# A change to a kernel

A Trainium2 kernel in Tile for eight cores. Each change is traced through the code before it is run; then its result is given, and at the end why.

## The inputs

From the reference program:

~~~python
D_MODEL = 1024
BATCH = 1
SEQ = 1024
DEPTH = 1
RET_HEADS = 4
RET_DK = 128
RET_DV = 128
RET_CHUNK = 128
RET_FWD_DECAY_OFFSET = 5.0
RET_BWD_DECAY_OFFSET = 5.5
RET_THETA_BASE = 10000.0
DIFF_HEADS = 4
DIFF_DH = 64
DIFF_DV = 2 * DIFF_DH
Q_BLOCK = 128
N_BUCKETS = 32
MAX_DISTANCE = 128
N_EXPERTS = 16
EXPERT_FF = 1024
CAPACITY_FACTOR = 2
NORM_EPS = 1e-6
RET_QK_W = RET_HEADS * RET_DK
RET_V_W = RET_HEADS * RET_DV
DIFF_QK_W = DIFF_HEADS * DIFF_DH
DIFF_V_W = DIFF_HEADS * DIFF_DV
N_BRANCHES = 2
IN_SIZES = (RET_QK_W, RET_QK_W, RET_V_W, RET_V_W,
            DIFF_QK_W, DIFF_QK_W, DIFF_QK_W, DIFF_QK_W, DIFF_V_W,
            D_MODEL, D_MODEL)
IN_COLS = sum(IN_SIZES)
kernel_name = 'hybrid_retention_diffattn_ec_moe'
_drawn_inputs = setup_float32
def setup_float32(seed: int = 0) -> dict:
    key = jax.random.key(0)
    ks = jax.random.split(key, 24)
    f32 = jnp.float32
    nrm = lambda k, shape, s: jax.random.normal(k, shape, f32) * s
    gain = lambda k, shape: 1.0 + 0.02 * jax.random.normal(k, shape, f32)
    L, D = DEPTH, D_MODEL
    return {
        'x': nrm(ks[0], (BATCH, SEQ, D), 1.0),
        'c': nrm(ks[1], (BATCH, D), 1.0),
        'w_ada': nrm(ks[2], (L, D, 6 * D), D ** -0.5),
        'b_ada': nrm(ks[3], (L, 6 * D), 0.01),
        'norm_mix_g': gain(ks[4], (L, D)),
        'w_in': nrm(ks[5], (L, D, IN_COLS), D ** -0.5),
        'ret_gn_g': gain(ks[6], (L, RET_V_W)),
        'diff_subln_g': gain(ks[7], (L, DIFF_DV)),
        'lambda_q1': nrm(ks[8], (L, DIFF_DH), 0.1),
        'lambda_k1': nrm(ks[9], (L, DIFF_DH), 0.1),
        'lambda_q2': nrm(ks[10], (L, DIFF_DH), 0.1),
        'lambda_k2': nrm(ks[11], (L, DIFF_DH), 0.1),
        'w_ret_out': nrm(ks[12], (L, RET_V_W, D), RET_V_W ** -0.5),
        'w_diff_out': nrm(ks[13], (L, DIFF_V_W, D), DIFF_V_W ** -0.5),
        'w_o': nrm(ks[14], (L, D, D), D ** -0.5),
        'rel_bias': nrm(ks[15], (N_BUCKETS, DIFF_HEADS), 0.5),
        'norm_ffn_g': gain(ks[16], (L, D)),
        'w_router': nrm(ks[17], (L, D, N_EXPERTS), D ** -0.5),
        'w_exp_gate': nrm(ks[18], (L, N_EXPERTS, D, EXPERT_FF), D ** -0.5),
        'w_exp_up': nrm(ks[19], (L, N_EXPERTS, D, EXPERT_FF), D ** -0.5),
        'w_exp_down': nrm(ks[20], (L, N_EXPERTS, EXPERT_FF, D), EXPERT_FF ** -0.5),
        'final_g': gain(ks[21], (D,)),
    }
def setup_float32(seed=0):
    import zlib
    import numpy as np
    out = dict(_drawn_inputs(seed))
    spreads = {}
    factors = {'b_ada': 3.06,
     'norm_mix_g': 3.633,
     'ret_gn_g': 4.72,
     'diff_subln_g': 6.559,
     'lambda_q1': 3.116,
     'lambda_k1': 8.0,
     'lambda_q2': 8.0,
     'norm_ffn_g': 3.662,
     'final_g': 2.749}
    for name, (base, spread) in spreads.items():
        noise = np.random.default_rng([zlib.crc32(name.encode()), seed]).standard_normal(out[name].shape)
        drawn = base * np.exp(spread * noise) if base else spread * noise
        out[name] = __import__('jax').numpy.asarray(drawn.astype(out[name].dtype))
    for name, factor in factors.items():
        out[name] = (out[name] * factor).astype(out[name].dtype)
    return out
def setup_inputs():
    return {k: jnp.asarray(v).astype(jnp.bfloat16) for k, v in setup_float32(0).items()}
~~~

## The kernel

This version passes the check below. Parts that the changes do not touch are left out, as marked.

~~~python
import math
from contextlib import ExitStack
import numpy as np
import concourse.bass as bass
from concourse import mybir
from concourse.libnrt import (
    PhysicalAddress,
    get_dma_mask_from_physical,
    logical_to_physical_core_id,
)
F32, F16, BF16 = mybir.dt.float32, mybir.dt.float16, mybir.dt.bfloat16
ALU = mybir.AluOpType
AF = mybir.ActivationFunctionType
X = mybir.AxisListType.X
GROUPS = [list(range(8))]
# ... lines 16 to 41 left out
def _consts():
    p = np.arange(128)
    ident = np.eye(128)
    swap = np.zeros((128, 128))
    swap[p, p ^ 1] = 1
    tri = (p[:, None] < p[None, :]).astype(float)
    ones = np.ones((128, 128))
    iota = np.broadcast_to(p[None, :] - 1000.0, (128, 128))
    blob = np.concatenate([ident, swap, tri, ones, iota], 1).astype(np.float16)
# ... lines 51 to 55 left out
    S = np.repeat(sin, 2, axis=1).T.copy()
# ... lines 57 to 65 left out
    for pid in range(8):
# ... lines 67 to 81 left out
def kernel(tc, ins, outs):
    nc = tc.nc
    V, A, T, G, SY = nc.vector, nc.scalar, nc.tensor, nc.gpsimd, nc.sync
# ... lines 85 to 90 left out
    pid = SY.partition_id()
# ... lines 92 to 94 left out
    pw = es.enter_context(tc.tile_pool(name="pw", bufs=1))
    pp = es.enter_context(tc.tile_pool(name="pp", bufs=1))
    dr = es.enter_context(tc.tile_pool(name="dr", bufs=1, space=bass.MemoryType.DRAM))
    ps = es.enter_context(tc.tile_pool(name="ps", bufs=1, space=bass.MemoryType.PSUM))
    em = ExitStack()
    pm = em.enter_context(tc.tile_pool(name="pm", bufs=1))
    ee = ExitStack()
    pe = ee.enter_context(tc.tile_pool(name="pe", bufs=1))
    def wide(name, dt=F32, n=1024):
        return ps.tile([128, n], dt, name=name, tag="w", bufs=2)
    def narrow(name, dt=F32, n=512, p=128):
        return ps.tile([p, n], dt, name=name, tag="n", bufs=4)
    def bcast(o, i, shared=None, **pat):
        with tc.collective(replica_groups=GROUPS, shared_outs=[o], sems=1) as cc:
            (r,) = cc.sems
            inc = cc.remote_dma_broadcast_einops(o, i, remote_sem=r, **pat)
            cc.wait_inc(r, inc, acquire=[o])
    def pair_send(o, i):
        with tc.collective(replica_groups=GROUPS, shared_outs=[o], sems=2) as cc:
            recv, ps_ = cc.sems
            passed = cc.remote_sem_update_broadcast(ps_).ins
            for arm in tc.SwitchCoreId([mybir.EngineType.Pool], n=512):
                me = arm.logical % 8
                pd = logical_to_physical_core_id(arm.logical - me + (me ^ 1), arm.node_id_4, trn_type="TRN2")
                pa = PhysicalAddress.from_phys(pd)
                mask = get_dma_mask_from_physical(arm.pa.phys, pd)
                assert bin(mask).count("1") == 16
                cc.remote_dma(o, i, remote_sem=recv, pid=pa.pnc, routing_id=pa.rid, dma_engine_mask=mask)
            cc.wait_inc(recv, 16, acquire=[o])
            cc.wait_inc(ps_, passed.remote_sem_inc(), acquire=[o])
# ... lines 125 to 127 left out
    def load(o, i, after=None, depth=2):
        ins_ = SY.dma_start(out=o, in_=i).ins
        if depth and len(big) >= depth:
            tc.add_manual_dep(ins_, big[-depth], SYNC, reason="bounded DMA backlog")
        if after is not None:
            tc.add_manual_dep(ins_, after, SYNC, reason="DMA behind an exchange")
        big.append(ins_.name)
        return ins_
    ccol = pe.tile([128, 1], BF16, name="ccol")
    A.dma_start(out=ccol[:], in_=ins["c"][0, :].rearrange("(p o) -> p o", o=1))
    wada = pw.tile([128, 6144], BF16, name="wada", tag="w3")
    A.dma_start(out=wada[:, 0:2048], in_=ins["w_ada"][0, :, 0:2048])
    warm = pe.tile([128, 1], F32, name="warm")
    V.memset(warm[:], 0.0)
    A.activation(warm[:], warm[:], AF.Tanh)
    xb = pm.tile([128, 8, 1024], BF16, name="xb", tag="b0")
    xh = xb[:, 0:4]
    for j in range(4):
        load(xh[:, j], ins["x"][0, bass.ds(sd * 512 + j * 128, 128)], depth=0)
    blob = pp.tile([128, 640], F16, name="blob")
    ident, swap, tri, ones, iota = (blob[:, k * 128 : (k + 1) * 128] for k in range(5))
    load(blob[:], blob_d[:, :], depth=0)
    vecs = pe.tile([72, 128], BF16, name="vecs")
    G.dma_start(out=vecs[0:48], in_=ins["b_ada"][0].rearrange("(a b) -> a b", b=128))
    G.dma_start(out=vecs[48:56], in_=ins["norm_mix_g"][0].rearrange("(a b) -> a b", b=128))
    relb = pe.tile([32, 1], BF16, name="relb")
    G.dma_start(out=relb[:], in_=ins["rel_bias"][:, :])
    G.dma_start(out=vecs[56:64], in_=ins["norm_ffn_g"][0].rearrange("(a b) -> a b", b=128))
    G.dma_start(out=vecs[64:72], in_=ins["final_g"][:].rearrange("(a b) -> a b", b=128))
    oneh = pe.tile([32, 2048], F16, name="oneh")
    load(oneh[:], oneh_d[bass.ds(sd, 1)].rearrange("o p a -> (o p) a"), depth=0)
    onesf = pe.tile([1, 128], F32, name="onesf")
    V.memset(onesf[:], 1.0)
    mhalf = pp.tile([128, 4], F32, name="mhalf")
    V.memset(mhalf[:], -0.5)
    csig = pe.tile([128, 1], F32, name="csig")
    A.activation(csig[:], ccol[:], AF.Tanh, scale=0.5)
    V.tensor_scalar(csig[:], csig[:], 0.5, 0.5, op0=ALU.mult, op1=ALU.add)
    cs = pe.tile([128, 1], F16, name="cs")
    V.tensor_mul(cs[:], csig[:], ccol[:])
    def mod_mine(col0, n, name):
        pm_ = narrow("mps" + name)
# ... lines 170 to 174 left out
        return mine, every, c.ins.name
    def mod_sum(every, col0, n, name):
        m = pe.tile([128, n], F32, name="mod" + name)
        V.tensor_reduce(m[:], every[:].rearrange("p r n -> p n r"), axis=X, op=ALU.add)
# ... lines 179 to 181 left out
    bcast(every1[:], mine1[:], repeat="R p f -> S p R f")
    w_in = ins["w_in"]
    wcols = pw.tile([128, 8, 896], BF16, name="wcols", tag="w2")
    wgts = pw.tile([128, 8, 512], BF16, name="wgts", tag="w1")
    def load_cols(all_, o, parts, after=None, depth=4):
# ... lines 187 to 189 left out
        for base, w in parts:
            load(t[:, :, o : o + w], w_in[0, :, bass.ds(hd * w + base, w)].rearrange("(k p) c -> p k c", p=128),
                 after=after, depth=depth)
            o += w
        return t
    wdk = load_cols(wcols, 128, [(2560, 64), (2816, 64)], after=mine1_name)
# ... lines 196 to 198 left out
    def heat(lhsT, rhs, n):
        p = narrow("heat")
        for _ in range(n):
            T.matmul(p[:], lhsT, rhs, start=True, stop=True)
    heat(xh[:, 0, 0:128], xh[:, 0, 0:512], 8)
    ss = [pe.tile([128, 1], F32, name=f"ss{j}") for j in range(5)]
    dg = pe.tile([128, 4, 128], F16, name="dg")
    def square(eng, j, lo, hi, k):
        jk = xb[:, 4 + j, lo:hi]
        if eng is A:
            A.activation(jk, xh[:, j, lo:hi], AF.Square, accum_out=ss[k][:])
        else:
            V.tensor_tensor_reduce(
                out=jk, in0=xh[:, j, lo:hi], in1=xh[:, j, lo:hi], scale=1.0, scalar=0.0,
                op0=ALU.mult, op1=ALU.add, accum_out=ss[k][:],
            )
    square(A, 0, 0, 1024, 0)
    square(V, 1, 0, 1024, 1)
    square(A, 2, 0, 1024, 2)
    square(V, 3, 0, 512, 3)
    square(A, 3, 512, 1024, 4)
    rsj = [pe.tile([128, 1], F32, name=f"rs{j}") for j in range(4)]
    for j in range(4):
        if j == 3:
            G.tensor_tensor(ss[3][:], ss[3][:], ss[4][:], op=ALU.add)
        G.tensor_scalar(rsj[j][:], ss[j][:], 1.0 / 1024, EPS, op0=ALU.mult, op1=ALU.add)
        G.tensor_tensor(rsj[j][:], rsj[j][:], mhalf[:, 0:1], op=ALU.pow)
    lamr = pe.tile([1, 4, 64], BF16, name="lamr")
    for k, n in enumerate(("lambda_q1", "lambda_k1", "lambda_q2", "lambda_k2")):
        G.dma_start(out=lamr[:, k], in_=ins[n][:, :])
    gnc = pe.tile([128, 2], BF16, name="gnc")
    G.dma_start(out=gnc[:, 0:1], in_=ins["ret_gn_g"][0, :].rearrange("(p o) -> p o", o=1))
    G.dma_start(out=gnc[:, 1:2], in_=ins["diff_subln_g"][0, :].rearrange("(p o) -> p o", o=1))
    p = narrow("pvec")
    T.matmul(p[:, 0:72], vecs[:], ident[0:72, 0:72], start=True, stop=True)
    vec = pp.tile([128, 72], F32, name="vec")
    for j in range(3):
        V.tensor_scalar(dg[:, j], ident, rsj[j][:], None, op0=ALU.mult)
    V.tensor_copy(vec[:], p[:, 0:72])
    relbw = pe.tile([32, 32], F16, name="relbw")
    V.tensor_scalar(relbw[:], relb[:].to_broadcast([32, 32]), -1.0, None, op0=ALU.mult)
    p = narrow("pbv")
# ... lines 241 to 243 left out
    A.copy(bsb[:], p[:])
    SY.dma_start(out=bvd[:], in_=bsb[0:128:32, :])
# ... lines 246 to 248 left out
    load(rotc[:], rot_d[bass.ds(sd, 1)].rearrange("o p a t -> (o p) a t"))
    tb = pe.tile([128, 2, 896], F16, name="tb")
    SY.dma_start(out=tb[:], in_=bass.AP(tensor=bvd[:].tensor, offset=bvd[:].offset, ap=[[1, 128], [1024, 2], [1, 896]]))
    wq = load_cols(wcols, 512, [(0, 128)])
    pidc = pe.tile([128, 1420], F16, name="pidc")
    load(pidc[:], pidc_d[bass.ds(pid, 1)].rearrange("o p a -> (o p) a"))
# ... lines 255 to 257 left out
    for q in range(2):
        load(wada[:, 2048 + q * 2048 : 4096 + q * 2048], ins["w_ada"][0, :, 2048 + q * 2048 : 4096 + q * 2048])
    wrt = pp.tile([128, 8, 16], BF16, name="wrt")
    load(wrt[:], ins["w_router"][0].rearrange("(k p) e -> p k e", p=128))
    heat(xh[:, 0, 0:128], xh[:, 0, 0:512], 3)
    mod1 = mod_sum(every1, 0, 16, "a")
    scl1 = pe.tile([128, 8], F32, name="scl1")
    V.scalar_tensor_tensor(scl1[:], mod1[:, 8:16], 1.0, vec[:, 48:56], op0=ALU.add, op1=ALU.mult)
    V.tensor_scalar(dg[:, 3], ident, rsj[3][:], None, op0=ALU.mult)
    hT = pw.tile([128, 8, 512], F16, name="hT", tag="w0")
    for k in range(8):
        tp = (wide if k in (0, 1, 6) else narrow)("tp", n=512)[:]
        for j in range(4):
            T.matmul(tp[:, j * 128 : (j + 1) * 128], xh[:, j, k * 128 : (k + 1) * 128], dg[:, j], start=True, stop=True)
        if k % 2:
            A.activation(hT[:, k], tp, AF.Identity, scale=scl1[:, k : k + 1], bias=mod1[:, k : k + 1])
        else:
            V.tensor_scalar(hT[:, k], tp, scl1[:, k : k + 1], mod1[:, k : k + 1], op0=ALU.mult, op1=ALU.add)
# ... lines 276 to 279 left out
    def projT(w):
        p = narrow("pj")
# ... lines 282 to 302 left out
    S = [dict() for _ in range(4)]
    sts = pe.tile([128, 128], F16, name="sts")
    yrecv = pm.tile([128, 8, 2, 64], F16, name="yrecv")
    grecv = pm.tile([128, 4, 8, 64], F16, name="grecv")
# ... lines 307 to 312 left out
    S = [dict() for _ in range(4)]
# ... lines 314 to 324 left out
    for name_, w_ in (("dk", wdk), ("dq", wdq), ("k", wk), ("q", wq), ("rg", wg)):
        proj_steps(name_, w_)
    OPS["dkc"] = lambda: A.copy(dk[0], W["dk"][:])
    OPS["qdm"] = lambda: A.mul(qd[:], W["dq"][:], -0.125)
    def v_steps(t):
        def mm():
            p = W["v", t] = narrow("pv")
# ... lines 332 to 334 left out
        OPS[f"vd{t}"] = lambda: A.copy(vd[0][:, t], W["v", t][:, 0:128])
# ... lines 336 to 338 left out
    def rot_steps(n, dst):
# ... lines 340 to 342 left out
        OPS["raw" + n] = lambda: A.copy(raw[:], W[n][:])
        def sw():
            p = W["sw" + n] = narrow("psw")
# ... lines 346 to 349 left out
        OPS["add" + n] = lambda: V.tensor_add(dst[:], t1[:], t2[:])
# ... lines 351 to 353 left out
    def _():
        V.tensor_mul(qTd[:], qT[:], qdec)
    @step("lam")
    def _():
        for k in range(2):
            V.tensor_tensor_reduce(out=lj[:], in0=lamr[:, 2 * k], in1=lamr[:, 2 * k + 1], scale=1.0, scalar=0.0,
                                   op0=ALU.mult, op1=ALU.add, accum_out=lt[:, k : k + 1])
        A.activation(lt[:, 0:2], lt[:, 0:2], AF.Exp)
        V.scalar_tensor_tensor(lt[:, 2:3], lt[:, 0:1], -1.0, lt[:, 1:2], op0=ALU.mult, op1=ALU.add)
        V.tensor_scalar(lt[:, 2:3], lt[:, 2:3], -LAM_INIT, None, op0=ALU.add)
    @step("lamm")
    def _():
        p = W["lamm"] = narrow("plam")
# ... lines 367 to 369 left out
    def _():
        p = W["kdT"] = narrow("pkd", F16, 512)
        for t in range(4):
            T.transpose(p[:, t * 128 : (t + 1) * 128], kT[:, t * 128 : (t + 1) * 128], ident)
    @step("kdm")
    def _():
        V.tensor_copy(kwf[:], kw)
        for t in range(4):
            A.mul(kd[:, t], W["kdT"][:, t * 128 : (t + 1) * 128], kwf[:, t : t + 1])
    @step("st")
    def _():
        p = W["st"] = narrow("pst")
# ... lines 382 to 384 left out
    def _():
        V.tensor_tensor(st0[:], W["st"][:, 0:128].unsqueeze(1).to_broadcast([128, 8, 128]),
                        peer.unsqueeze(2).to_broadcast([128, 8, 128]), op=ALU.mult)
        V.tensor_scalar(gnf[:, 0:1], gnc[:, 0:1], 0.5, None, op0=ALU.mult)
        V.tensor_scalar(gnf[:, 1:2], gnc[:, 1:2], 1.0 - LAM_INIT, None, op0=ALU.mult)
    @step("pss")
    def _():
        p = W["pss"] = narrow("pss")
        for r in range(8):
            T.matmul(p[:, 0:128], ident, st1[:, r], start=(r == 0), stop=(r == 7))
    OPS["sts"] = lambda: A.copy(sts[:], W["pss"][:, 0:128])
    OPS["tg"] = lambda: A.activation(tg[:], W["rg"][:], AF.Tanh, scale=0.5)
    OPS["sil"] = lambda: V.scalar_tensor_tensor(sil[:], tg[:], 1.0, W["rg"][:], op0=ALU.add, op1=ALU.mult)
    def gate_steps(c):
        proj_steps(f"g{c}", wgt[:, :, c * 128 : (c + 1) * 128])
        OPS[f"gt{c}"] = lambda: A.activation(gsend[:, :, c, :], W[f"g{c}"][:].rearrange("p (s i) -> p s i", i=64), AF.Tanh, scale=0.5)
# ... lines 401 to 403 left out
    def _():
        p = W["m2"] = narrow("mps2")
# ... lines 406 to 408 left out
    def tile_steps(j):
        s = S[j]
        js = slice(j * 128, (j + 1) * 128)
        mx = pe.tile([128, 6], F32, name="mx", tag="mx", bufs=4)
        st = pe.tile([128, 5], F32, name="st", tag="st", bufs=4)
        bs = pe.tile([128, 6], F32, name="bs", tag="bs", bufs=4)
        rr = pe.tile([128, 2], F32, name="rr", tag="rr", bufs=4)
        rec = pe.tile([128, 2], F32, name="rec", tag="rec", bufs=4)
        yn = s["yn"] = pe.tile([128, 2, 128], F16, name="yn", tag="yn", bufs=4)
        def score(i, x):
            r = slice(0, 64) if i == 0 else slice(64, 128)
            def mm():
                p = s["p" + x] = wide("pS")
                for sec in range(2):
                    T.matmul(p[:, sec * 512 : (sec + 1) * 512], qd[r, js], dk[sec][r], start=True, stop=True)
            OPS[f"S{j}{x}"] = mm
            def ttr():
                sb = s["sb" + x] = pe.tile([128, 1024], F32, name="sb", tag="sb", bufs=3)
                V.tensor_tensor_reduce(
                    out=sb[:].rearrange("p (a b) -> p a b", a=2), in0=s["p" + x][:].rearrange("p (a b) -> p a b", a=2),
                    in1=bias_view(j), scale=1.0, scalar=3.0e38, op0=ALU.add, op1=ALU.min, accum_out=mx[:, i : i + 1],
                )
            OPS[f"X{j}{x}"] = ttr
            def ex():
                e = s["e" + x] = pe.tile([128, 1024], F16, name="e", tag="e", bufs=4)
                A.activation(e[:], s["sb" + x][:], AF.Exp, scale=-1.0, bias=mx[:, i : i + 1], accum_out=mx[:, 4 + i : 5 + i])
# ... lines 435 to 438 left out
        def _():
            V.reciprocal(rec[:], mx[:, 4:6])
            dga = s["dga"] = pe.tile([128, 2, 128], F16, name="dga", tag="dga", bufs=2)
            V.tensor_scalar(dga[:, 0], ident, rec[:, 0:1], None, op0=ALU.mult)
            V.tensor_scalar(dga[:, 1], ident, rec[:, 1:2], nlam[:], op0=ALU.mult, op1=ALU.mult)
        def mix(hf, x):
            def tr():
                p = s["T" + x] = narrow("pT")
                for k4 in range(4):
                    kt = hf * 4 + k4
                    for i, y_ in enumerate("ab"):
# ... lines 450 to 452 left out
            def cp():
                if hf == 0:
                    s["at"] = pe.tile([128, 8, 128], F16, name="at", tag="at", bufs=2)
                dst = s["at"][:, hf * 4 : hf * 4 + 4].rearrange("p a b -> p (a b)")
                if hf and j % 2:
                    V.tensor_copy(dst, s["T" + x][:])
                else:
                    A.copy(dst, s["T" + x][:])
# ... lines 461 to 463 left out
        @step(f"R{j}")
        def _():
            p = s["R"] = narrow("pR")
# ... lines 467 to 469 left out
        def _():
            s["sT"] = pe.tile([128, 4, 128], F16, name="sT", tag="sT", bufs=2)
            V.tensor_mul(s["sT"][:], s["R"][:].rearrange("p (k q) -> p k q", k=4), dec_view(j))
        @step(f"O{j}r")
        def _():
            o = s["o"] = narrow("pO", F32, 256)
# ... lines 476 to 479 left out
        def _():
# ... lines 481 to 483 left out
        def _():
            jk = pe.tile([128, 128], F16, name="jk", tag="jk", bufs=2)
            A.activation(jk[:], s["o"][:, 0:128], AF.Square, scale=128 ** -0.5, accum_out=st[:, 4:5])
        @step(f"bn{j}")
        def _():
            V.bn_stats(bs[:], s["o"][:, 128:256])
            V.bn_aggr(st[:, 2:4], bs[:])
        @step(f"pw{j}")
        def _():
            G.tensor_scalar(rr[:], st[:, 3:5], EPS, None, op0=ALU.add)
            G.tensor_tensor(rr[:], rr[:], mhalf[:, 0:2], op=ALU.pow)
        @step(f"yr{j}")
        def _():
            V.tensor_scalar(s["yn"][:, 0], s["o"][:, 128:256], st[:, 2:3], rr[:, 0:1], op0=ALU.subtract, op1=ALU.mult)
        @step(f"yd{j}")
        def _():
            A.mul(s["yn"][:, 1], s["o"][:, 0:128], rr[:, 1:2])
        @step(f"Y{j}")
        def _():
            p = s["Y"] = narrow("pY", F16, 256)
            T.transpose(p[:, 0:128], s["yn"][:, 0], ident)
            T.transpose(p[:, 128:256], s["yn"][:, 1], ident)
        @step(f"ur{j}")
        def _():
            V.scalar_tensor_tensor(
                ysend[:, 2 * j : 2 * j + 2, 0, :], s["Y"][:, 0:128].rearrange("p (a b) -> p a b", a=2), gnf[:, 0:1],
                sil[:, js].rearrange("p (a b) -> p a b", a=2), op0=ALU.mult, op1=ALU.mult,
            )
        @step(f"ud{j}")
        def _():
            A.mul(ysend[:, 2 * j : 2 * j + 2, 1, :], s["Y"][:, 128:256].rearrange("p (a b) -> p a b", a=2), gnf[:, 1:2])
    for j_ in range(4):
        tile_steps(j_)
    ORDER = """
        lam lamm nlam dk v2 dkc v1 vd2 vr2 v3 vr1 vd1 v0 vr3 vd3 dq vd0 vr0 kvx k qdm S0a rawk S0b X0a q t1k E0a X0b
        S1a rawq swk X1a S1b E0b swq rg t2q E1a D0 X1b S2a tg g0 t2k E1b addk sil X2a kdT gt0 S2b g2 kdm X2b t1q addq
        st gt2 S3a st0 T0a T0b at0a qtd R1 sta E2a X3a R0 g3 at0b sT1 E3a sT0 D1 S3b gt3 pss X3b T1a sts T1b at1a R2
        E3b at1b O0r O0d bn0 O1r sq0 E2b O1d bn1 pw0 g1 sT2 sq1 D2 yd0 pw1 D3 yr0 T2a yd1 yr1 gt1 T2b at2a Y0 R3 at2b
        ur0 T3a sT3 ud0 T3b at3a O2r at3b O2d bn2 O3r sq2 O3d bn3 pw2 m2 sq3 pw3 yr2 yd2 Y1 m2c ud1 ur1 Y2 yd3 yr3 ud2
        ur2 Y3 ud3 ur3
    """.split()
    assert sorted(ORDER) == sorted([*OPS, "kvx", "sta"])
    cut = ORDER.index("kvx")
    for name_ in ORDER[:cut]:
        OPS[name_]()
    pair_send(kv[1][:], kv[0][:])
    with tc.collective(replica_groups=GROUPS, shared_outs=[st1[:], every2[:], grecv[:], yrecv[:]], sems=4) as cc:
        gates_left = 4
        for name_ in ORDER[cut + 1 :]:
            if name_ == "sta":
                inc = cc.remote_dma_broadcast_einops(st1[:], st0[:], remote_sem=cc.sems[0], rearrange="R p S f -> S p R f")
                cc.wait_inc(cc.sems[0], inc, acquire=[st1[:]])
                continue
            OPS[name_]()
            if name_ == "m2c":
                inc = cc.remote_dma_broadcast_einops(every2[:], mine2[:], remote_sem=cc.sems[1], repeat="R p f -> S p R f")
                cc.wait_inc(cc.sems[1], inc, acquire=[every2[:]])
            if name_.startswith("gt"):
                gates_left -= 1
                if gates_left == 0:
                    inc = cc.remote_dma_broadcast_einops(grecv[:], gsend[:], remote_sem=cc.sems[2], rearrange="R p S c i -> S p c R i")
                    cc.wait_inc(cc.sems[2], inc, acquire=[grecv[:]])
        inc = cc.remote_dma_broadcast_einops(yrecv[:], ysend[:], remote_sem=cc.sems[3], rearrange="R p S b i -> S p R b i")
        cc.wait_inc(cc.sems[3], inc, acquire=[yrecv[:]])
    wrd = pm.tile([128, 8, 1024], BF16, name="wrd", tag="b0")
    wro, wdo = wrd[:, 0:4], wrd[:, 4:8]
    for q in range(4):
        for t, n in ((wro, "w_ret_out"), (wdo, "w_diff_out")):
            load(t[:, q], ins[n][0, q * 128 : (q + 1) * 128], depth=4)
    wo = pm.tile([128, 8, 1024], BF16, name="wo", tag="b1")
    for q in range(8):
        load(wo[:, q], ins["w_o"][0, q * 128 : (q + 1) * 128], depth=4)
    xo = pm.tile([128, 1024], BF16, name="xo")
    for s in range(2):
        load(xo[s * 64 : (s + 1) * 64], ins["x"][0, bass.ds(pid * 64 + s * 512, 64)], depth=4)
    mod2 = mod_sum(every2, 16, 32, "b")
    mod2h = pe.tile([128, 24], F16, name="mod2h")
    V.tensor_scalar(mod2h[:, 0:8], mod2[:, 0:8], 0.5, None, op0=ALU.mult)
    V.tensor_copy(mod2h[:, 8:16], mod2[:, 24:32])
    V.tensor_copy(mod2h[:, 16:24], vec[:, 64:72])
    g2s = pp.tile([128, 16], F32, name="g2s")
    V.scalar_tensor_tensor(g2s[:, 0:8], mod2[:, 16:24], 1.0, vec[:, 56:64], op0=ALU.add, op1=ALU.mult)
    V.tensor_copy(g2s[:, 8:16], mod2[:, 8:16])
    sh2h = pe.tile([128, 8], F16, name="sh2h")
    V.tensor_copy(sh2h[:], mod2[:, 8:16])
    wrg = pp.tile([128, 8, 16], F16, name="wrg")
    V.tensor_tensor(wrg[:], wrt[:], g2s[:, 0:8].unsqueeze(2).to_broadcast([128, 8, 16]), op=ALU.mult)
    tabs = {}
    for q, nm_ in enumerate(("ga1", "ga2", "fg")):
        p = wide("ptab")
        for k in range(8):
            T.matmul(p[:, k * 128 : (k + 1) * 128], mod2h[:, q * 8 + k : q * 8 + k + 1].to_broadcast([128, 128]), ident,
                     start=True, stop=True)
        t = pp.tile([128, 1024], F16, name="tab" + nm_)
        A.copy(t[:], p[:])
        tabs[nm_] = t
    plc = narrow("plg", F32, 16)
    for k in range(8):
        T.matmul(plc[:, 0:16], sh2h[:, k : k + 1].to_broadcast([128, 128]), wrt[:, k], start=(k == 0), stop=(k == 7))
    rcon = pp.tile([128, 16], F32, name="rcon")
    V.tensor_copy(rcon[:], plc[:])
# ... lines 585 to 595 stand in the diff
    load_expert(1, "up", pw, "w3")
    heat(ident, blob[:, 0:512], 4)
    mg = pm.tile([128, 2, 4, 128], F16, name="mg")
    for c in range(2):
        p = wide("pM")
        for b, w in ((0, wro), (1, wdo)):
            for h4 in range(4):
                cc_ = 2 * h4 + c
                for hh in range(4):
                    T.matmul(
                        p[:, b * 512 + h4 * 128 : b * 512 + (h4 + 1) * 128], w[:, hh, cc_ * 128 : (cc_ + 1) * 128],
                        yrecv[:, 2 * hh : 2 * hh + 2, b, :], start=(hh == 0), stop=(hh == 3),
                    )
        ma = pm.tile([128, 512], F16, name="ma", tag="ma", bufs=2)
        mb = pm.tile([128, 512], F16, name="mb", tag="mb", bufs=1)
        V.scalar_tensor_tensor(ma[:], grecv[:, c].rearrange("p r i -> p (r i)"), 1.0, p[:, 0:512], op0=ALU.add, op1=ALU.mult)
        V.scalar_tensor_tensor(mb[:], grecv[:, 2 + c].rearrange("p r i -> p (r i)"), 1.0, p[:, 512:1024], op0=ALU.add, op1=ALU.mult)
        V.tensor_add(mg[:, c].rearrange("p a b -> p (a b)"), ma[:], mb[:])
    x2 = pp.tile([128, 1024], F32, name="x2")
    jk2 = pm.tile([128, 1024], BF16, name="jk2")
    s2 = pp.tile([128, 2], F32, name="s2")
    def finish_norm(s_, nm):
        r_ = pp.tile([128, 2], F32, name="rr" + nm)
        V.tensor_add(r_[:, 0:1], s_[:, 0:1], s_[:, 1:2])
        V.tensor_scalar(r_[:, 0:1], r_[:, 0:1], 1.0 / 1024, EPS, op0=ALU.mult, op1=ALU.add)
        G.tensor_tensor(r_[:, 1:2], r_[:, 0:1], mhalf[:, 0:1], op=ALU.pow)
        return r_[:, 1:2]
    pX = [narrow("pX") for _ in range(2)]
    for c in range(2):
        for hf in range(2):
            for h4 in range(4):
                T.matmul(pX[hf][:], mg[:, c, h4], wo[:, 2 * h4 + c, hf * 512 : (hf + 1) * 512],
                         start=(c == 0 and h4 == 0), stop=(c == 1 and h4 == 3))
    for hf in range(2):
        fs = slice(hf * 512, (hf + 1) * 512)
        p = pX[hf]
        V.tensor_mul(x2[:, fs], p[:], tabs["ga1"][:, fs])
        V.tensor_add(x2[:, fs], x2[:, fs], xo[:, fs])
        A.activation(jk2[:, fs], x2[:, fs], AF.Square, accum_out=s2[:, hf : hf + 1])
    r2 = finish_norm(s2, "2")
    h2 = pp.tile([128, 1024], F16, name="h2")
    V.tensor_scalar(h2[:, 0:512], x2[:, 0:512], r2, None, op0=ALU.mult)
    A.mul(h2[:, 512:1024], x2[:, 512:1024], r2)
# ... lines 639 to 653 stand in the diff
                           op0=ALU.add, op1=ALU.max, accum_out=sm[:, 0:1])
    V.tensor_scalar(sm[:, 1:2], sm[:, 0:1], -1.0, None, op0=ALU.mult)
    af = pl.tile([128, 16], F32, name="af")
    A.activation(af[:], lg[:], AF.Exp, bias=sm[:, 1:2], accum_out=sm[:, 2:3])
    V.reciprocal(sm[:, 3:4], sm[:, 2:3])
    V.tensor_scalar(af[:], af[:], sm[:, 3:4], None, op0=ALU.mult)
    aT = pl.tile([128, 8, 2], F32, name="aT")
    h2all = pl.tile([128, 8, 1024], F16, name="h2all", tag="h2all")
    with tc.collective(replica_groups=GROUPS, shared_outs=[aT[:], h2all[:]], sems=2) as cc:
        inc = cc.remote_dma_broadcast_einops(aT[:], af[:].rearrange("p (s e) -> p s e", e=2), remote_sem=cc.sems[0], rearrange="R p S e -> S p R e")
        cc.wait_inc(cc.sems[0], inc, acquire=[aT[:]])
# ... lines 665 to 798 stand in the diff
            pd = logical_to_physical_core_id(arm.logical - me, arm.node_id_4, trn_type="TRN2")
            if me == 0:
                n = 0
# ... lines 802 to 817 stand in the diff
~~~

## The check

Each version is built for the chip and then run in the instruction-level simulator with its race detector on. The run must end, and the outputs must be finite and agree with the reference within bounds. A version can fail by a data race, a semaphore race, a deadlock, NaN or inf, wrong values, a read of memory that it has not written, or a refusal by the build. The simulator fills memory that was never written with NaN and refuses most reads of bytes that still belong to an earlier tile. Tile gives a tile its slot at its first write; tiles of one tag take their slots in the order in which the code first writes them, while other ready work may be reordered; a deadlock over slots is found when the kernel is built.

## Change 1, to the kernel above

~~~diff
--- before.py
+++ after.py
@@ -585,11 +585,11 @@
     identf = pp.tile([128, 128], F32, name="identf")
     V.tensor_copy(identf[:], ident)
     wexp = {}
-    def load_expert(e, nm_, pool, tag):
+    def load_expert(e, nm_, pool, tag, after=None):
         t = pool.tile([128, 8, 1024], BF16, name=f"we{e}{nm_}", tag=tag)
         wexp[e, nm_] = t
         for q in range(8):
-            load(t[:, q], ins["w_exp_" + nm_][0, e, q * 128 : (q + 1) * 128], depth=4)
+            load(t[:, q], ins["w_exp_" + nm_][0, e, q * 128 : (q + 1) * 128], after=after if q == 0 else None, depth=4)
     load_expert(0, "gate", pw, "w2")
     load_expert(0, "up", pw, "w0")
     load_expert(1, "gate", pw, "w1")
@@ -639,15 +639,20 @@
     ee.close()
     pl_ctx = ExitStack()
     pl = pl_ctx.enter_context(tc.tile_pool(name="pl", bufs=1, reuse_waits="tile"))
-    p = narrow("ph2", F16, 1024)
-    for k in range(8):
-        T.transpose(p[:, k * 128 : (k + 1) * 128], h2[:, k * 128 : (k + 1) * 128], ident)
-    h2T = pl.tile([128, 8, 128], F16, name="h2T")
-    V.tensor_copy(h2T[:, 0:4].rearrange("p a b -> p (a b)"), p[:, 0:512])
-    A.copy(h2T[:, 4:8].rearrange("p a b -> p (a b)"), p[:, 512:1024])
+    h2T = []
+    for hf in range(2):
+        p = narrow("ph2", F16, 512)
+        for k in range(4):
+            T.transpose(p[:, k * 128 : (k + 1) * 128], h2[:, hf * 512 + k * 128 : hf * 512 + (k + 1) * 128], ident)
+        t = pl.tile([128, 4, 128], F16, name=f"h2T{hf}")
+        if hf:
+            A.copy(t[:].rearrange("p a b -> p (a b)"), p[:])
+        else:
+            V.tensor_copy(t[:].rearrange("p a b -> p (a b)"), p[:])
+        h2T.append(t)
     p = narrow("plg")
     for k in range(8):
-        T.matmul(p[:, 0:16], h2T[:, k], wrg[:, k], start=(k == 0), stop=(k == 7))
+        T.matmul(p[:, 0:16], h2T[k // 4][:, k % 4], wrg[:, k], start=(k == 0), stop=(k == 7))
     sm = pl.tile([128, 4], F32, name="sm")
     lg = pl.tile([128, 16], F32, name="lg")
     V.tensor_tensor_reduce(out=lg[:], in0=p[:, 0:16], in1=rcon[:], scale=1.0, scalar=-3.0e38,
@@ -665,134 +670,183 @@
         inc = cc.remote_dma_broadcast_einops(h2all[:], h2[:], remote_sem=cc.sems[1], repeat="R p f -> S p R f")
         cc.wait_inc(cc.sems[1], inc, acquire=[h2all[:]])
     a16 = pl.tile([128, 8, 2], F16, name="a16")
-    V.tensor_copy(a16[:], aT[:])
-    rank = narrow("prank", F32, 16)
+    a16_name = V.tensor_copy(a16[:], aT[:]).ins.name
+    load_expert(0, "down", pm, "b0", after=a16_name)
+    load_expert(1, "down", pm, "b1")
     cw = pl.tile([128, 2], BF16, name="cw")
     V.memset(cw[:, 0:1], 1.0)
     V.memset(cw[:, 1:2], 0.5)
-    rowb = []
-    for e in range(2):
-        p = wide("pA")
+    BY_ACT = ((2, 4, 6), (1, 3, 5))
+    xin = [pl.tile([128, 8, 128], F16, name=f"xin{e}") for e in range(2)]
+    gs = [pl.tile([128, 1], F32, name=f"gs{e}") for e in range(2)]
+    P = [pl.tile([128, 8, 128], F16, name=f"P{e}") for e in range(2)]
+    PT = [pl.tile([128, 1024], F16, name=f"PT{e}") for e in range(2)]
+    pA = [[None, None], [None, None]]
+    rowb = [pl.tile([128, 1024], F32, name=f"rowb{e}") for e in range(2)]
+    cmp_ = [[None] * 8 for _ in range(2)]
+    prank, sel, cx, slot = [None, None], [None, None], [None, None], [None, None]
+    def rows_pe(e, hf):
+        p = pA[e][hf] = (wide if hf else narrow)("pA", n=512)
+        for r in range(4):
+            T.transpose(p[:, r * 128 : (r + 1) * 128], aT[:, hf * 4 + r, e : e + 1].to_broadcast([128, 128]), identf[:])
+    def rows_copy(e, hf):
+        dst = rowb[e][:, hf * 512 : (hf + 1) * 512]
+        if hf:
+            V.tensor_copy(dst, pA[e][hf][:])
+        else:
+            A.copy(dst, pA[e][hf][:])
+    def compare(e, r):
+        t = cmp_[e][r] = pl.tile([128, 1024], BF16, name="cmp", tag="cmp", bufs=14)
+        if r in BY_ACT[e]:
+            A.activation(t[:], rowb[e][:], AF.Sign, scale=-1.0, bias=aT[:, r, e : e + 1])
+        else:
+            V.tensor_scalar(t[:], rowb[e][:], aT[:, r, e : e + 1], None, op0=ALU.is_lt)
+    def count(e, warm):
+        prank[e] = narrow("prank", F32, 8)
         for r in range(8):
-            T.transpose(p[:, r * 128 : (r + 1) * 128], aT[:, r, e : e + 1].to_broadcast([128, 128]), identf[:])
-        t = pl.tile([128, 1024], F32, name="rowb", tag="rowb", bufs=2)
-        A.copy(t[:], p[:])
-        rowb.append(t)
-    ACT_R = ((2, 5), (1, 4, 6))
-    cmp_ = [[None] * 8 for _ in range(2)]
-    for e in range(2):
+            w_ = cw[:, 1:2] if r in BY_ACT[e] else cw[:, 0:1]
+            for i in range(8):
+                T.matmul(prank[e][:, i : i + 1], cmp_[e][r][:, i * 128 : (i + 1) * 128], w_, start=(r == 0), stop=(r == 7))
+            if warm:
+                heat(ident, blob[:, 0:512], 1)
+    def select(e):
+        t = sel[e] = pl.tile([128, 8], F16, name=f"sel{e}")
+        V.tensor_scalar(t[:], prank[e][:], 127.75 - 64 * len(BY_ACT[e]), None, op0=ALU.is_lt)
+        cum = pl.tile([128, 8], F32, name=f"cum{e}")
+        V.tensor_tensor_scan(cum[:], ones[:, 0:8], t[:], 0.0, op0=ALU.mult, op1=ALU.add)
+        cx[e] = pl.tile([128, 8], F16, name=f"cx{e}")
+        V.tensor_sub(cx[e][:], cum[:], t[:])
+    def slots_pe(e):
+        p = prank[e] = narrow("pslot", F32, 8)
+        T.matmul(p[:], tri, sel[e][:], start=True, stop=False)
+        T.matmul(p[:], ones, cx[e][:], start=False, stop=True)
+    def onehot(e):
+        t = slot[e] = pl.tile([128, 8], F16, name=f"slot{e}")
+        V.scalar_tensor_tensor(t[:], sel[e][:], -1000.0, prank[e][:], op0=ALU.mult, op1=ALU.add)
+        for q in range(2):
+            V.tensor_tensor(P[e][:, q * 4 : q * 4 + 4], iota.unsqueeze(1).to_broadcast([128, 4, 128]),
+                            t[:, q * 4 : q * 4 + 4].unsqueeze(2).to_broadcast([128, 4, 128]), op=ALU.is_equal)
+    def gather(e):
+        for d2 in range(4):
+            p = narrow("pG", F32, 256)
+            for dd in range(2):
+                d = d2 * 2 + dd
+                for r in range(8):
+                    T.matmul(p[:, dd * 128 : (dd + 1) * 128], h2all[:, r, d * 128 : (d + 1) * 128], P[e][:, r], start=(r == 0), stop=(r == 7))
+            for dd in range(2):
+                d = d2 * 2 + dd
+                src = p[:, dd * 128 : (dd + 1) * 128]
+                if d2 % 2:
+                    A.activation(xin[e][:, d], src, AF.Identity, scale=g2s[:, d : d + 1], bias=g2s[:, 8 + d : 9 + d])
+                else:
+                    V.tensor_scalar(xin[e][:, d], src, g2s[:, d : d + 1], g2s[:, 8 + d : 9 + d], op0=ALU.mult, op1=ALU.add)
+    def gates_of(e):
+        p = narrow("pgs", F32, 1)
         for r in range(8):
-            t = pl.tile([128, 1024], BF16, name="cmp", tag="cmp", bufs=8)
-            cmp_[e][r] = t
-            if r in ACT_R[e]:
-                A.activation(t[:], rowb[e][:], AF.Sign, scale=-1.0, bias=aT[:, r, e : e + 1])
-            else:
-                V.tensor_scalar(t[:], rowb[e][:], aT[:, r, e : e + 1], None, op0=ALU.is_lt)
-    for e in range(2):
-        for i in range(8):
-            for r in range(8):
-                w_ = cw[:, 1:2] if r in ACT_R[e] else cw[:, 0:1]
-                T.matmul(rank[:, i * 2 + e : i * 2 + e + 1], cmp_[e][r][:, i * 128 : (i + 1) * 128], w_, start=(r == 0), stop=(r == 7))
-    sel = pl.tile([128, 8, 2], F16, name="sel")
-    for e in range(2):
-        V.tensor_scalar(sel[:, :, e], rank[:].rearrange("p (r e) -> p r e", e=2)[:, :, e], 127.75 - 64 * len(ACT_R[e]), None, op0=ALU.is_lt)
-    cum = pl.tile([128, 8, 2], F32, name="cum")
-    for e in range(2):
-        V.tensor_tensor_scan(cum[:, :, e], ones[:, 0:8], sel[:, :, e], 0.0, op0=ALU.mult, op1=ALU.add)
-    cx = pl.tile([128, 8, 2], F16, name="cx")
-    V.tensor_sub(cx[:], cum[:], sel[:])
-    p = narrow("pslot")
-    T.matmul(p[:, 0:16], tri, sel[:].rearrange("p a b -> p (a b)"), start=True, stop=False)
-    T.matmul(p[:, 0:16], ones, cx[:].rearrange("p a b -> p (a b)"), start=False, stop=True)
-    slot = pl.tile([128, 16], F32, name="slot")
-    V.scalar_tensor_tensor(slot[:], sel[:].rearrange("p a b -> p (a b)"), -1000.0, p[:, 0:16], op0=ALU.mult, op1=ALU.add)
-    P = pl.tile([128, 8, 2, 128], F16, name="P")
-    for r in range(8):
-        for e in range(2):
-            V.tensor_scalar(P[:, r, e], iota, slot[:, r * 2 + e : r * 2 + e + 1], None, op0=ALU.is_equal)
-    heat(ident, cmp_[1][7][:, 0:512], 8)
-    xin = pl.tile([128, 8, 256], F16, name="xin")
-    for d in range(8):
-        p = narrow("pG")
-        for r in range(8):
-            T.matmul(p[:, 0:256], h2all[:, r, d * 128 : (d + 1) * 128], P[:, r].rearrange("p e c -> p (e c)"), start=(r == 0), stop=(r == 7))
-        if d % 2:
-            A.activation(xin[:, d], p[:, 0:256], AF.Identity, scale=g2s[:, d : d + 1], bias=g2s[:, 8 + d : 9 + d])
-        else:
-            V.tensor_scalar(xin[:, d], p[:, 0:256], g2s[:, d : d + 1], g2s[:, 8 + d : 9 + d], op0=ALU.mult, op1=ALU.add)
-    p = narrow("pgs")
-    for e in range(2):
-        for r in range(8):
-            T.matmul(p[:, e : e + 1], P[:, r, e], a16[:, r, e : e + 1], start=(r == 0), stop=(r == 7))
-    gs = pl.tile([128, 2], F32, name="gs")
-    V.tensor_copy(gs[:], p[:, 0:2])
-    load_expert(0, "down", pm, "b0")
-    load_expert(1, "down", pm, "b1")
-    y = pl.tile([128, 2, 1024], BF16, name="y")
-    PT = pl.tile([128, 2, 1024], F16, name="PT")
-    acts = []
-    for e in range(2):
-        act = pl.tile([128, 8, 128], BF16, name="act", tag="act", bufs=2)
-        acts.append(act)
-        for fg in range(2):
-            p = wide("pE")
-            for m, nm_ in enumerate(("gate", "up")):
-                for f4 in range(4):
-                    f = fg * 4 + f4
-                    for d in range(8):
-                        T.matmul(p[:, m * 512 + f4 * 128 : m * 512 + (f4 + 1) * 128], wexp[e, nm_][:, d, f * 128 : (f + 1) * 128],
-                                 xin[:, d, e * 128 : (e + 1) * 128], start=(d == 0), stop=(d == 7))
-            sa = pl.tile([128, 512], F32, name="sa", tag="sa", bufs=2)
-            A.activation(sa[:], p[:, 0:512], AF.Silu)
-            V.tensor_mul(act[:, fg * 4 : fg * 4 + 4].rearrange("p a b -> p (a b)"), sa[:], p[:, 512:1024])
+            T.matmul(p[:], P[e][:, r], a16[:, r, e : e + 1], start=(r == 0), stop=(r == 7))
+        V.tensor_copy(gs[e][:], p[:])
+    def scatter_mat(e):
         p = narrow("pPT", F16, 1024)
         for r in range(8):
-            T.transpose(p[:, r * 128 : (r + 1) * 128], P[:, r, e], ident)
-        V.tensor_scalar(PT[:, e], p[:], gs[:, e : e + 1], None, op0=ALU.mult)
+            T.transpose(p[:, r * 128 : (r + 1) * 128], P[e][:, r], ident)
+        V.tensor_scalar(PT[e][:], p[:], gs[e][:], None, op0=ALU.mult)
+    acts = [pl.tile([128, 8, 128], BF16, name=f"act{e}") for e in range(2)]
+    pE = {}
+    def expert_pe(e, fg):
+        p = pE[e, fg] = wide("pE")
+        for m, nm_ in enumerate(("gate", "up")):
+            for f4 in range(4):
+                f = fg * 4 + f4
+                for d in range(8):
+                    T.matmul(p[:, m * 512 + f4 * 128 : m * 512 + (f4 + 1) * 128], wexp[e, nm_][:, d, f * 128 : (f + 1) * 128],
+                             xin[e][:, d], start=(d == 0), stop=(d == 7))
+    def expert_act(e, fg):
+        p = pE[e, fg]
+        sa = pl.tile([128, 512], F32, name="sa", tag="sa", bufs=2)
+        A.activation(sa[:], p[:, 0:512], AF.Silu)
+        V.tensor_mul(acts[e][:, fg * 4 : fg * 4 + 4].rearrange("p a b -> p (a b)"), sa[:], p[:, 512:1024])
+    rows_pe(0, 0)
+    rows_pe(0, 1)
+    rows_pe(1, 0)
+    rows_pe(1, 1)
+    rows_copy(0, 0)
+    rows_copy(0, 1)
+    for r in range(8):
+        compare(0, r)
+    rows_copy(1, 0)
+    rows_copy(1, 1)
+    count(0, True)
+    for r in range(4):
+        compare(1, r)
+    select(0)
+    slots_pe(0)
+    compare(1, 4)
+    compare(1, 5)
+    onehot(0)
+    heat(ident, blob[:, 0:512], 3)
+    compare(1, 6)
+    compare(1, 7)
+    gather(0)
+    count(1, False)
+    select(1)
+    gates_of(0)
+    expert_pe(0, 0)
+    slots_pe(1)
+    onehot(1)
+    expert_act(0, 0)
+    expert_pe(0, 1)
+    expert_act(0, 1)
+    gather(1)
+    gates_of(1)
+    fin = [pl.tile([128, 8, 512], BF16, name=f"fin{hf}", tag=("h2all", "fin1")[hf]) for hf in range(2)]
+    for hf in range(2):
+        G.memset(fin[hf][:], 0.0)
+    scatter_mat(0)
+    expert_pe(1, 0)
+    expert_act(1, 0)
+    scatter_mat(1)
+    expert_pe(1, 1)
+    expert_act(1, 1)
+    CH = ((0, 512), (512, 768), (768, 1024))
+    y = pl.tile([128, 2, 1024], BF16, name="y")
     x3 = pl.tile([128, 1024], F32, name="x3")
     jk3 = pl.tile([128, 1024], BF16, name="jk3")
-    s3 = pp.tile([128, 2], F32, name="s3")
-    psends, precvs = [], []
+    s3 = pp.tile([128, 4], F32, name="s3")
+    psends = [(pl if ci == 2 else pw).tile([128, 8, hi - lo], BF16, name=f"psend{ci}", tag=("w2", "w0", "s2")[ci]) for ci, (lo, hi) in enumerate(CH)]
+    precvs = [(pl if ci == 2 else pw).tile([128, 8, hi - lo], BF16, name=f"precv{ci}", tag=("w1", "w3", "r2")[ci]) for ci, (lo, hi) in enumerate(CH)]
+    with tc.collective(replica_groups=GROUPS, shared_outs=[t[:] for t in precvs], sems=3) as cc:
+        for ci, (lo, hi) in enumerate(CH):
+            w_ = hi - lo
+            for e in range(2):
+                p = narrow("pD", F32, w_)
+                for f in range(8):
+                    T.matmul(p[:], acts[e][:, f], wexp[e, "down"][:, f, lo:hi], start=(f == 0), stop=(f == 7))
+                V.tensor_mul(y[:, e, lo:hi], p[:], tabs["ga2"][:, lo:hi])
+            for r in range(8):
+                p = narrow("pC", F32, w_)
+                for e in range(2):
+                    T.matmul(p[:], PT[e][:, r * 128 : (r + 1) * 128], y[:, e, lo:hi], start=(e == 0), stop=(e == 1))
+                if r % 2:
+                    V.tensor_copy(psends[ci][:, r], p[:])
+                else:
+                    A.copy(psends[ci][:, r], p[:])
+            inc = cc.remote_dma_broadcast_einops(precvs[ci][:], psends[ci][:], remote_sem=cc.sems[ci], rearrange="R p S f -> S p R f")
+            cc.wait_inc(cc.sems[ci], inc, acquire=[precvs[ci][:]])
+    for ci, (lo, hi) in enumerate(CH):
+        p = narrow("pF", F32, hi - lo)
+        for r in range(8):
+            T.matmul(p[:], ident, precvs[ci][:, r], start=(r == 0), stop=(r == 7))
+        V.tensor_add(x3[:, lo:hi], p[:], x2[:, lo:hi])
+        A.activation(jk3[:, lo:hi], x3[:, lo:hi], AF.Square, accum_out=s3[:, ci : ci + 1])
+        if ci == 1:
+            V.tensor_add(s3[:, 3:4], s3[:, 0:1], s3[:, 1:2])
+    r3 = finish_norm(s3[:, 2:4], "3")
+    fo = [pl.tile([128, 512], BF16, name=f"fo{hf}") for hf in range(2)]
     for hf in range(2):
         fs = slice(hf * 512, (hf + 1) * 512)
-        for e in range(2):
-            p = narrow("pD")
-            for f in range(8):
-                T.matmul(p[:], acts[e][:, f], wexp[e, "down"][:, f, fs], start=(f == 0), stop=(f == 7))
-            if e:
-                V.tensor_copy(y[:, e, fs], p[:])
-            else:
-                A.copy(y[:, e, fs], p[:])
-        psend = pw.tile([128, 8, 512], BF16, name=f"psend{hf}", tag=("w2", "w0")[hf])
-        for r in range(8):
-            p = narrow("pC")
-            for e in range(2):
-                T.matmul(p[:], PT[:, e, r * 128 : (r + 1) * 128], y[:, e, fs], start=(e == 0), stop=(e == 1))
-            if r % 2:
-                V.tensor_copy(psend[:, r], p[:])
-            else:
-                A.copy(psend[:, r], p[:])
-        psends.append(psend)
-        precvs.append(pw.tile([128, 8, 512], BF16, name=f"precv{hf}", tag=("w1", "w3")[hf]))
-    with tc.collective(replica_groups=GROUPS, shared_outs=[t[:] for t in precvs], sems=2) as cc:
-        for hf in range(2):
-            inc = cc.remote_dma_broadcast_einops(precvs[hf][:], psends[hf][:], remote_sem=cc.sems[hf], rearrange="R p S f -> S p R f")
-            cc.wait_inc(cc.sems[hf], inc, acquire=[precvs[hf][:]])
-    for hf in range(2):
-        fs = slice(hf * 512, (hf + 1) * 512)
-        p = narrow("pF")
-        for r in range(8):
-            T.matmul(p[:], ident, precvs[hf][:, r], start=(r == 0), stop=(r == 7))
-        V.tensor_mul(x3[:, fs], p[:], tabs["ga2"][:, fs])
-        V.tensor_add(x3[:, fs], x3[:, fs], x2[:, fs])
-        A.activation(jk3[:, fs], x3[:, fs], AF.Square, accum_out=s3[:, hf : hf + 1])
-    r3 = finish_norm(s3, "3")
-    fo = pl.tile([128, 1024], BF16, name="fo")
-    V.scalar_tensor_tensor(fo[:], x3[:], r3, tabs["fg"][:], op0=ALU.mult, op1=ALU.mult)
-    fin = pl.tile([128, 8, 1024], BF16, name="fin", tag="h2all")
-    G.memset(fin[:], 0.0)
-    with tc.collective(replica_groups=GROUPS, shared_outs=[fin[:, 1:8]], sems=2) as cc:
-        recv, gone = cc.sems
+        V.scalar_tensor_tensor(fo[hf][:], x3[:, fs], r3, tabs["fg"][:, fs], op0=ALU.mult, op1=ALU.mult)
+    with tc.collective(replica_groups=GROUPS, shared_outs=[t[:, 1:8] for t in fin], sems=3) as cc:
+        recv, gone = cc.sems[0:2], cc.sems[2]
         passed = cc.remote_sem_update_broadcast(gone).ins
         for arm in tc.SwitchCoreId([mybir.EngineType.Pool], n=512):
             me = arm.logical % 8
@@ -802,16 +856,22 @@
                 for src in range(1, 8):
                     sp_ = logical_to_physical_core_id(arm.logical + src, arm.node_id_4, trn_type="TRN2")
                     n += bin(get_dma_mask_from_physical(sp_, pd)).count("1")
-                cc.wait_inc(recv, n, acquire=[fin[:, 1:8]])
+                for hf in range(2):
+                    cc.wait_inc(recv[hf], n, acquire=[fin[hf][:, 1:8]])
                 continue
             pa = PhysicalAddress.from_phys(pd)
             mask = get_dma_mask_from_physical(arm.pa.phys, pd)
-            cc.remote_dma(fin[:, me], fo[:], remote_sem=recv, pid=pa.pnc, routing_id=pa.rid, dma_engine_mask=mask)
-        cc.wait_inc(gone, passed.remote_sem_inc(), acquire=[fin[:, 1:8]])
-    for s in range(2):
-        SY.dma_start(out=out[0, s * 512 : s * 512 + 64], in_=fo[s * 64 : (s + 1) * 64])
-    for s in range(2):
-        SY.dma_start(out=out[0, s * 512 + 64 : (s + 1) * 512].rearrange("(r i) f -> i r f", i=64), in_=fin[s * 64 : (s + 1) * 64, 1:8])
+            for hf in range(2):
+                cc.remote_dma(fin[hf][:, me], fo[hf][:], remote_sem=recv[hf], pid=pa.pnc, routing_id=pa.rid, dma_engine_mask=mask)
+        cc.wait_inc(gone, passed.remote_sem_inc(), acquire=[t[:, 1:8] for t in fin])
+    for hf in range(2):
+        fs = slice(hf * 512, (hf + 1) * 512)
+        for s in range(2):
+            A.dma_start(out=out[0, s * 512 : s * 512 + 64, fs], in_=fo[hf][s * 64 : (s + 1) * 64])
+    for hf in range(2):
+        fs = slice(hf * 512, (hf + 1) * 512)
+        for s in range(2):
+            SY.dma_start(out=out[0, s * 512 + 64 : (s + 1) * 512, fs].rearrange("(r i) f -> i r f", i=64), in_=fin[hf][s * 64 : (s + 1) * 64, 1:8])
     pl_ctx.close()
     em.close()
     es.close()
~~~

### Trace

1. The diff, hunk by hunk.
   - `load_expert` gains `after`, used for q == 0 only.
   - `h2T` becomes two tiles from two narrow PSUM tiles [128,512] F16.
   - The routing section is split per expert: `P`, `PT`, `xin`, `gs`, `sel`, `cum`, `cx`, `slot`. Tag "cmp" has 14 slots, and `prank` is [128,8] F32 with its loops reordered.
   - The "down" loads move earlier, into pm tags b0 and b1.
   - The scatter goes in three chunks on three semaphores. `ga2` is now applied before the scatter, and psend/precv use w2, w0, s2 and w1, w3, r2.
   - `fin` and `fo` are split in halves with `recv[0]`, `recv[1]` and `gone`. The local output DMAs move to the A queue.

2. `h2T`: for hf=0, k=0..3 reads `h2` columns 0..511; for hf=1 it reads 512..1023. `h2T[k // 4][:, k % 4]` gives block k, so k=7 is tile 1, block 3. PSUM is written as F16 by transposes in even, unit-step runs, which is legal.

3. `load_expert(0, "down", pm, "b0", after=a16_name)`: is b0 still read? `wrd` was last read by the pM matmuls, emitted earlier, and b1's `wo` by pX. Tile tracks those readers. `a16` depends on the aT exchange, which waits on no later load.

4. Row broadcast: `rows_pe(0,0)` uses a narrow tile, `(0,1)` a wide one, `(1,0)` narrow, `(1,1)` wide. The tags have 4 and 2 slots, so all four are live at once without a cycle. hf=1, r=3 reads `aT[:, 7, e]` into columns 384..511, and `rows_copy` puts it at 896..1023. F32 goes through `identf`, also F32.

5. "cmp" with 14 slots: expert 0 takes slots 0..7 and expert 1's r=0..5 take 8..13. `compare(1,6)` needs slot 0, whose last reader is in `count(0, True)`, emitted earlier. No slot cycle follows.

6. `count`, order of matmuls. The code is `for r in range(8): ... for i in range(8): T.matmul(prank[e][:, i : i + 1], ..., start=(r == 0), stop=(r == 7))`. The removed code ran i outside and r inside, so each column's group closed before the next opened. Now eight groups are open together in one bank. Does a start on column 1 disturb column 0? The Trainium skill's PSUM page says a first matmul clears the written bits of the whole 2 KiB bank on the quadrants it writes, while the data stays. It also says a matmul without that flag overwrites where the bit is clear.
   - r=0, i=0: all bits cleared, column 0 written, bit 0 set.
   - r=0, i=1: all bits cleared, bit 0 included, then bit 1 set.
   - r=0, i=7: after it only bit 7 is set.
   - r=1, i=0: start is False and bit 0 is clear, so column 0 is overwritten with block 1's count and block 0's count is lost. Columns 1..6 go the same way. Column 7 adds correctly.
   - r=2..7: all bits are set, so the counts add. Heat matmuls between them use other narrow tiles, hence other banks.

7. Effect: columns 0..6 hold the count over blocks 1..7 only. Block 0 is on Vector for both experts (`BY_ACT = ((2, 4, 6), (1, 3, 5))`), so its loss removes a number from 0 to 128. The threshold, 127.75 - 192 = -64.25, is right for a full count: Sign weighted 0.5 shifts each of three blocks by -64, and a self tie adds 0.5. With one block missing, a token of true rank about 140 reads about 122 and passes. Roughly 128·8/7, about 146, are selected instead of 128.

8. `slots_pe` numbers the selected in block order: `tri` counts within a block and `ones` on `cx` counts earlier blocks. Slots 128 and above give -872 and up, while `iota` ends at -873, so no one-hot row matches. Tokens at the end of the sequence are dropped and unworthy earlier tokens take their places. All numbers stay finite. Expert outputs weighted by their gates are missing or added for several rows per expert, which is much larger than rounding.

9. F16 `slot`: could this rounding be a fault too? Its values are integers within ±1024, exact in F16, so `is_equal` is sound. `slots_pe` itself has one group, start then stop, over the same eight columns. That part closes.

10. `gather`: dd is outside and r inside, so columns 0..127 finish before columns 128..255 start. The clear hits bits only and nothing accumulates further in the first half. `gates_of`, pD, pC and pF each hold one group. The order reversed in `count` is not repeated there.

11. `fin[0]` takes tag "h2all". The last reader of `h2all` is `gather(1)`, emitted before the memset, and the tile order is kept. The `remote_dma` into `fin[hf][:, me]` writes columns 1..7 for me=1..7, and the memset covers the rest of partitions and rows. Two receive semaphores each wait for the summed n of one half, which seven senders supply. `wait_inc` on `gone` acquires both halves.

12. `y` is multiplied by `ga2` columns before the scatter. `ga2` is the same in every partition (broadcast matmul), so moving it past the token sum is exact apart from rounding. `s3[:, 3:4]` is the sum of chunks 0 and 1, then `finish_norm(s3[:, 2:4], ...)` adds chunk 2. All three parts are written before that.

13. Space. Tags in pl grow by 12 KiB (cmp), 8 (fin1), 4 (s2) and 4 (r2). Bytes with every tag held throughout: pw 65536, pm 48128, pp about 15064, pl about 104860, in all about 233588. The 208 KiB usable is about 212,800. This exceeds the room if each pool keeps all its tags apart for its whole life. Many of these tiles have disjoint lifetimes (cmp and rowb end before y, x3, jk3, s2, r2), and whether the builder lets them share addresses is not settled by the printed lines. A build refusal is thus a real second possibility.

14. Weighing: the lost block-0 count in step 6 occurs on every schedule, since TensorE runs its matmuls in program order. On the chip it raises no error and yields finite, wrong routing. The space refusal would come earlier but rests on placement that the code does not show. The forecast is wrong values from `count`, with a refusal for space as the rival.

Verdict before the run: it gives wrong values (chance of passing: 4 in 100).

### Result

The version was refused by the build.

~~~text
ValueError: Not enough space for pool "pl" with 102.59375 kb per partition, max_allocated=0 in MemoryType.SB. There was 82.03125 kb per partition left
Pool allocated at kernel.py:753
~~~

## Trying a fix

The message asks 102.59375 KiB, 105056 bytes, for pool "pl" where 82.03125 KiB, 84000 bytes, are left. The printed tiles give exactly 105056 when every tag keeps its own bytes: 28672 for "cmp", 16384 for "h2all", 8192 for "fin1", 8192 for the two rowb, 4096 each for y, x3, "s2", "r2", both PT, both acts and both sa, 2048 for jk3, and the rest small. The 14 slots of "cmp" and the new "fin1", "s2" and "r2" set it off. A repair must save 21056 bytes. The comparisons and rowb are dead before the later tiles need room, so sharing their tags keeps all 14 slots and the three chunks. Step 6's fault in `count` also stands: each column's start clears its neighbours' written bits. Only the bank's first matmul may start.

~~~diff
--- before.py
+++ after.py
@@ -681,7 +681,7 @@
     gs = [pl.tile([128, 1], F32, name=f"gs{e}") for e in range(2)]
     P = [pl.tile([128, 8, 128], F16, name=f"P{e}") for e in range(2)]
-    PT = [pl.tile([128, 1024], F16, name=f"PT{e}") for e in range(2)]
+    PT = [pl.tile([128, 1024], F16, name=f"PT{e}", tag="cmp", bufs=14) for e in range(2)]
     pA = [[None, None], [None, None]]
-    rowb = [pl.tile([128, 1024], F32, name=f"rowb{e}") for e in range(2)]
+    rowb = [pl.tile([128, 1024], F32, name=f"rowb{e}", tag=f"row{e}") for e in range(2)]
     cmp_ = [[None] * 8 for _ in range(2)]
     prank, sel, cx, slot = [None, None], [None, None], [None, None], [None, None]
@@ -707,5 +707,5 @@
             w_ = cw[:, 1:2] if r in BY_ACT[e] else cw[:, 0:1]
             for i in range(8):
-                T.matmul(prank[e][:, i : i + 1], cmp_[e][r][:, i * 128 : (i + 1) * 128], w_, start=(r == 0), stop=(r == 7))
+                T.matmul(prank[e][:, i : i + 1], cmp_[e][r][:, i * 128 : (i + 1) * 128], w_, start=(r == 0 and i == 0), stop=(r == 7))
             if warm:
                 heat(ident, blob[:, 0:512], 1)
@@ -751,5 +751,5 @@
             T.transpose(p[:, r * 128 : (r + 1) * 128], P[e][:, r], ident)
         V.tensor_scalar(PT[e][:], p[:], gs[e][:], None, op0=ALU.mult)
-    acts = [pl.tile([128, 8, 128], BF16, name=f"act{e}") for e in range(2)]
+    acts = [pl.tile([128, 8, 128], BF16, name=f"act{e}", tag="cmp", bufs=14) for e in range(2)]
     pE = {}
     def expert_pe(e, fg):
@@ -763,5 +763,5 @@
     def expert_act(e, fg):
         p = pE[e, fg]
-        sa = pl.tile([128, 512], F32, name="sa", tag="sa", bufs=2)
+        sa = pl.tile([128, 512], F32, name="sa", tag="cmp", bufs=14)
         A.activation(sa[:], p[:, 0:512], AF.Silu)
         V.tensor_mul(acts[e][:, fg * 4 : fg * 4 + 4].rearrange("p a b -> p (a b)"), sa[:], p[:, 512:1024])
@@ -809,7 +809,7 @@
     expert_act(1, 1)
     CH = ((0, 512), (512, 768), (768, 1024))
-    y = pl.tile([128, 2, 1024], BF16, name="y")
-    x3 = pl.tile([128, 1024], F32, name="x3")
-    jk3 = pl.tile([128, 1024], BF16, name="jk3")
+    y = pl.tile([128, 2, 1024], BF16, name="y", tag="row0")
+    x3 = pl.tile([128, 1024], F32, name="x3", tag="row1")
+    jk3 = pl.tile([128, 1024], BF16, name="jk3", tag="cmp", bufs=14)
     s3 = pp.tile([128, 4], F32, name="s3")
     psends = [(pl if ci == 2 else pw).tile([128, 8, hi - lo], BF16, name=f"psend{ci}", tag=("w2", "w0", "s2")[ci]) for ci, (lo, hi) in enumerate(CH)]
~~~

Sharing saves 14336 bytes through "cmp" and 8192 through the row tags, leaving 82528 of 84000. Sixteen comparisons and nine later tiles are first written in an order where each slot's last reader comes earlier, so no cycle over slots arises. In `count`, columns 1 to 7 find clear bits at r=0 and overwrite, then all columns add. The risks are the builder's or simulator's view of groups continued without their own start, and a fault in the collectives hidden so far. Chance of passing: 80 in 100.

The patched version stopped with an error in the simulator.

~~~text
concourse.bass_interp.WorkerFailure: Worker process crashed during simulation: 1 (exit code 1), 2 (exit code 1), 3 (exit code 1), 4 (exit code 1), 5 (exit code 1), 6 (exit code 1), 7 (exit code 1), 8 (exit code 1)
Worker 1 raised RuntimeError: I-1826: start=False matmul into prank_1754 outside an open accumulation group in that PSUM bank (none started, already stopped, or the data belongs to another group): missing start=True?
(The other workers' errors are in this exception's `raised`, and on stderr.)
~~~

### A second try, on top of the first

The build now passes, so the first try's cause and cure for the space hold. Its patch of `count` fell short: `prank_1754` is that function's tile, and the simulator refuses a start=False matmul outside an open accumulation group of the bank. With r outside, columns 1 to 7 never start a group of their own, and column 0's stop at r=7 comes before their last matmuls. The message does not tell which of the two matmuls it met. Restoring a start for each column would bring back step 6's lost block 0, because every start clears the bank's bits. With a start for each column the order of the loops is therefore the fault itself. Each column must start, add eight blocks and stop before the next starts. Putting i outside and r inside supplies this, as `gather` does with dd outside.

~~~diff
--- before.py
+++ after.py
@@ -704,8 +704,8 @@
     def count(e, warm):
         prank[e] = narrow("prank", F32, 8)
-        for r in range(8):
-            w_ = cw[:, 1:2] if r in BY_ACT[e] else cw[:, 0:1]
-            for i in range(8):
-                T.matmul(prank[e][:, i : i + 1], cmp_[e][r][:, i * 128 : (i + 1) * 128], w_, start=(r == 0 and i == 0), stop=(r == 7))
+        for i in range(8):
+            for r in range(8):
+                w_ = cw[:, 1:2] if r in BY_ACT[e] else cw[:, 0:1]
+                T.matmul(prank[e][:, i : i + 1], cmp_[e][r][:, i * 128 : (i + 1) * 128], w_, start=(r == 0), stop=(r == 7))
             if warm:
                 heat(ident, blob[:, 0:512], 1)
~~~

Each column's group now closes before the next start, whose clearing touches only bits of finished sums, so all eight blocks count. This is the order that the passing kernel used. The heat matmuls stay between groups in other tiles. Expert 0's comparisons all have slots before `count(0, True)`, so no wait over slots closes a cycle. The space stays at 82528 of 84000 bytes. What remains is a fault later in the run, in the chunked exchange or the split `fin`. Chance of passing: 88 in 100.

The patched version passed the check.

The run confirms that the pool fits and the check accepts both patches (not run on a chip). They cure the shortage and step 6's loss, though no run tested either alone. "Each column must start, add eight blocks and stop" is false: by the chip's bits, one group with one start and its stop last also sums right. So is "Only the bank's first matmul may start". In the first try's list of areas "the rest small" is false too: both `xin` and both `P` take 4096 bytes each pair, and the `h2T` and `fo` pairs 2048 each. Given up: counting each comparison across all columns as it arrives.

## Why change 1 failed

The language's rule decides it: without `offset=`, only tiles of one tag share slots, so a tag's area counts for the pool's whole life, however short its tiles live. A tile without `tag=` counts under its `name=`: `h2T0` and `h2T1` are two areas. Before the change the same sum gave 76288 bytes, with eight "cmp" slots and `fin` whole in "h2all".

The second rule is the simulator's: as the message puts it, a start=False matmul here needs an open group in the bank. With i outside, each column's group had stopped before the next began.

On a chip. The build refuses this version, so no program exists and nothing reaches a chip.

The trace in hindsight. Step 13 reached the cause and then let it go. It put pl at "about 104860" (the true sum is 105056) and all pools at 233588 against about 212,800, then excused the excess because "many of these tiles have disjoint lifetimes". It assumed without checking that tiles of different tags might share addresses. The printed names decide it: `y`, `x3`, `jk3`, `PT` and `fo` carry no "cmp" or `rowb` tag, and sharing goes by tag. The pp part, "about 15064", is 15168 over the printed tiles with padding.

Step 14 also ranked a run-time fault first although a refusal for space precedes any run.

Step 6 is a sound reading of the Trainium skill's page on PSUM: seven columns lose their r=0 term. No run had a start on every column with r outside. The first try's run stopped on another form, with one start, at the simulator's rule on open groups.

Step 8 misnames the tokens that would be dropped. Slots are numbered by core block, and the load of `xo` gives core `pid` the rows from `pid * 64` and from `pid * 64 + 512`. The tokens past slot 127 therefore lie in the last cores' blocks, in both halves of the sequence, and not only at its end.

To carry over. When a change adds tags or `bufs` to a pool near the limit, add up every tag's slots times its largest tile in padded bytes, with no credit for disjoint lifetimes between tags without `offset=`, and compare with the space left. If the sum exceeds it, forecast the refusal ahead of any fault that needs a run.
